# A change to a kernel

A Trainium2 kernel in Tile. Each change is traced through the code before it is run; then its result is given, and at the end why.

## The inputs

From the reference program:

~~~python
D_MODEL = 1024
BATCH = 1
SEQ = 512
DEPTH = 1
MEM_LEN = 256
EPS = 1e-6
CONV_WIDTH = 4
SSD_EXPAND = 2
SSD_WIDTH = SSD_EXPAND * D_MODEL
SSD_HEAD_DIM = 64
SSD_HEADS = SSD_WIDTH // SSD_HEAD_DIM
SSD_GROUPS = 4
SSD_STATE = 128
SSD_CHUNK = 128
SSD_CONV_CH = SSD_WIDTH + 2 * SSD_GROUPS * SSD_STATE
LRU_WIDTH = 3 * D_MODEL // 2
LRU_BLOCKS = 16
LRU_BLOCK = LRU_WIDTH // LRU_BLOCKS
LRU_C = 8.0
MEM_HEADS = 4
MEM_HEAD_DIM = D_MODEL // MEM_HEADS
N_BRANCH = 3
SPLIT_POINTS = (
    SSD_WIDTH,
    SSD_WIDTH + SSD_CONV_CH,
    SSD_WIDTH + SSD_CONV_CH + SSD_HEADS,
    SSD_WIDTH + SSD_CONV_CH + SSD_HEADS + LRU_WIDTH,
    SSD_WIDTH + SSD_CONV_CH + SSD_HEADS + 2 * LRU_WIDTH,
    SSD_WIDTH + SSD_CONV_CH + SSD_HEADS + 2 * LRU_WIDTH + D_MODEL,
)
IN_WIDTH = SSD_WIDTH + SSD_CONV_CH + SSD_HEADS + 2 * LRU_WIDTH + D_MODEL + N_BRANCH * D_MODEL
kernel_name = "hybrid_ssd_rglru_memxattn_gated_block"
_first_inputs = setup_inputs
~~~

The reference program's inputs, by name, type and shape:

~~~text
x: float32 [1, 512, 1024]
mem: float32 [1, 256, 1024]
norm_g: float32 [1, 1024]
w_in: float32 [1, 1024, 12320]
ssd_conv_w: float32 [1, 4, 3072]
ssd_conv_b: float32 [1, 3072]
ssd_dt_bias: float32 [1, 32]
ssd_a_log: float32 [1, 32]
ssd_d: float32 [1, 32]
ssd_norm_g: float32 [1, 4, 512]
lru_conv_w: float32 [1, 4, 1536]
lru_conv_b: float32 [1, 1536]
lru_w_a: float32 [1, 16, 96, 96]
lru_b_a: float32 [1, 16, 96]
lru_w_x: float32 [1, 16, 96, 96]
lru_b_x: float32 [1, 16, 96]
lru_lambda: float32 [1, 1536]
mem_norm_g: float32 [1, 1024]
w_kv: float32 [1, 1024, 2048]
w_br_ssd: float32 [1, 2048, 1024]
w_br_lru: float32 [1, 1536, 1024]
w_br_mem: float32 [1, 1024, 1024]
w_out: float32 [1, 1024, 1024]
final_g: float32 [1024]
~~~

## The kernel

This version passes the check below. Parts that the changes do not touch are left out, as marked.

~~~python
from contextlib import ExitStack, nullcontext
import concourse.bass as bass
import concourse.tile as tile
from concourse import mybir
from concourse._compat import with_exitstack
F32 = mybir.dt.float32
F32R = mybir.dt.float32r
BF16 = mybir.dt.bfloat16
AF = mybir.ActivationFunctionType
ALU = mybir.AluOpType
AX = mybir.AxisListType
PSUM = bass.MemoryType.PSUM
DRAM = bass.MemoryType.DRAM
P = 128
S = 512
D = 1024
KD = D // P
NCH = S // P
EPS = 1e-6
GROUPS = 4
HPG = 8
GCH = 512
MEM = 256
BLK = 96
OFF_Z = 0
OFF_XS = 2048
OFF_B = 4096
OFF_C = 4608
OFF_DT = 5120
OFF_LG = 5152
OFF_LX = 6688
OFF_Q = 8224
OFF_G = 9248
class WeightStream:
    def __init__(self, nc, raw_pool, w_pool, ahead, raw_ahead, lo_engines):
# ... lines 36 to 40 left out
        self.lo_engines = lo_engines
        self.raws = []
        self.subs = []
        self.raw_tiles = {}
        self.pairs = {}
        self.lo_now = None
        self.lo_of = {}
        self.n_raw = 0
        self.behind = nullcontext
        self.n_sub = 0
        self.n_used = 0
    def add_cols(self, src, c0, n):
        if n == 0:
            return
        width = P * n
        r = len(self.raws)
        self.raws.append((src[:, c0:c0 + width].rearrange("(k p) c -> p k c", p=P), KD, width))
        for s in range(n):
            self.lo_of[len(self.subs)] = self.lo_now
            self.subs.append((r, KD, P, slice(0, KD), slice(s * P, (s + 1) * P)))
    def add_rows(self, src, r0, rows, c0):
        k = rows // P
        r = len(self.raws)
        self.raws.append((src[r0:r0 + rows, c0:c0 + 512].rearrange("(k p) c -> p k c", p=P), k, 512))
        for s in range(k // 2):
            self.subs.append((r, 2, 512, slice(2 * s, 2 * s + 2), slice(0, 512)))
    def add_branch(self, src, r0, rows, c0):
        k = rows // P
        r = len(self.raws)
        self.raws.append((src[r0:r0 + rows, c0:c0 + 512].rearrange("(k p) c -> p k c", p=P), k, 512))
        for s in range(2):
            self.lo_of[len(self.subs)] = self.lo_now
            self.subs.append((r, k, 256, slice(0, k), slice(s * 256, (s + 1) * 256)))
    def _load(self, upto):
        while self.n_raw <= min(upto, len(self.raws) - 1):
            src, k, w = self.raws[self.n_raw]
            t = self.raw_pool.tile([P, k * w], F32, tag="raw", name=f"raw{self.n_raw}")
            v = t.rearrange("p (k c) -> p k c", k=k)
            self.nc.sync.dma_start(v, src)
            self.raw_tiles[self.n_raw] = v
            self.n_raw += 1
    def advance(self, upto):
        while self.n_sub <= min(upto, len(self.subs) - 1):
            i = self.n_sub
            r, k, w, ks, cs = self.subs[i]
            self._load(r + self.raw_ahead)
            src = self.raw_tiles[r][:, ks, cs]
            hi = self.w_pool.tile([P, k * w], F32R, tag="whi", name=f"whi{i}").rearrange("p (k c) -> p k c", k=k)
            lo = self.w_pool.tile([P, k * w], F32R, tag="wlo", name=f"wlo{i}").rearrange("p (k c) -> p k c", k=k)
            with self.behind() if i < 4 else nullcontext():
                self.nc.scalar.copy(hi, src)
            lo_engine = self.lo_of.get(i) or self.lo_engines[i % len(self.lo_engines)]
            lo_engine.tensor_sub(lo, src, hi)
            self.pairs[i] = (hi, lo)
            self.n_sub += 1
    def next(self):
        i = self.n_used
        self.n_used += 1
        self.advance(i + self.ahead)
        return self.pairs.pop(i)
class Order:
    def __init__(self):
        self.items = []
        self.t = 0.0
    def at(self, key, fn):
        self.items.append((key, len(self.items), fn))
    def pe(self, length, fn):
        self.at(self.t, fn)
        self.t += length
        return self.t
    def emit(self):
        for _, _, fn in sorted(self.items, key=lambda it: it[:2]):
            fn()
def spread(a_units, b_steps, part=1.0):
    na, nb = len(a_units), len(b_steps)
    done = 0
    for i, u in enumerate(a_units):
        u()
        want = min(nb, int((i + 1) * nb / (na * part) + 1e-6))
        while done < want:
            b_steps[done]()
            done += 1
    while done < nb:
        b_steps[done]()
        done += 1
# ... lines 126 to 133 left out
):
    nc = tc.nc
    x2, mem2, out2 = x[0], mem[0], out[0]
    w_in2, w_kv2 = w_in[0], w_kv[0]
    w_ssd2, w_lru2, w_mem2, w_out2 = w_br_ssd[0], w_br_lru[0], w_br_mem[0], w_out[0]
    cp = ctx.enter_context(tc.tile_pool(name="consts", bufs=1))
    hp = ctx.enter_context(tc.tile_pool(name="hT", bufs=1))
    rawp = ctx.enter_context(tc.tile_pool(name="rawp", bufs=2))
    wp = ctx.enter_context(tc.tile_pool(name="wp", bufs=3))
    accp = ctx.enter_context(tc.tile_pool(name="accp", bufs=1))
    ssd_ctx = ctx.enter_context(ExitStack())
    sc = ssd_ctx.enter_context(tc.tile_pool(name="ssdc", bufs=1))
    pp = ctx.enter_context(tc.tile_pool(name="pp", bufs=1, space=PSUM))
    dp = ctx.enter_context(tc.tile_pool(name="dp", bufs=1, space=DRAM))
    V, A, G, T = nc.vector, nc.scalar, nc.gpsimd, nc.tensor
    def ps(tag, bufs=1):
        ps.n += 1
        return pp.tile([P, 512], F32, tag=tag, name=f"{tag}{ps.n}", bufs=bufs)
    ps.n = 0
    ws = WeightStream(nc, rawp, wp, 2, 1, [G, G, V])
    ident = cp.tile([P, P], F32, name="ident")
    tri = sc.tile([P, P], F32, name="tri")
    sel = sc.tile([P, P], F32, name="sel")
# ... lines 157 to 162 left out
    ones = sc.tile([1, P], F32, name="ones")
    G.memset(ones, 1.0)
    hTh = hp.tile([P, KD, S], F32R, tag="hTh", name="hTh")
    hTl = hp.tile([P, KD, S], F32R, tag="hTl", name="hTl")
    def split(hi, lo, src, lo_engine):
        first = A.copy(hi, src)
        lo_engine.tensor_sub(lo, src, hi)
        return first
    def norm_setup(pool, g_row, tagp):
        gb = pool.tile([P, D], F32, tag="gb", name=f"{tagp}gb")
        nc.sync.dma_start(gb, g_row.partition_broadcast(P))
        return [gb[:, 0:512], gb[:, 512:1024]]
    def norm_load(pool, src2, c, tagp, bufs):
        xt = pool.tile([P, D], F32, tag="xt", name=f"{tagp}x{c}", bufs=bufs)
        nc.sync.dma_start(xt, src2[c * P:(c + 1) * P, :])
        return xt
    def norm_chunk(pool, xt, gb, c, dst_h, dst_l, tagp, tags, meanwhile=None):
        junk = pool.tile([P, D], BF16, tag="junk", name=f"{tagp}j{c}")
        st = pool.tile([P, 3], F32, tag="st", name=f"{tagp}st{c}", bufs=4)
        A.activation(junk, xt, AF.Square, accum_out=st[:, 0:1])
# ... lines 183 to 189 left out
        for kk in range(2):
            pt = ps(tags[kk % len(tags)])
            for j in range(4):
                k = kk * 4 + j
# ... lines 194 to 199 left out
    mhalf = cp.tile([P, 1], F32, name="mhalf")
    G.memset(mhalf, -0.5)
    par1 = sc.tile([P, 120], F32, name="par1")
    par2 = cp.tile([P, 72], F32, name="par2")
    parb = cp.tile([BLK, 32], F32, name="parb")
    nparb = cp.tile([BLK, 16], F32, name="nparb")
    dbc = sc.tile([P, 32], F32, name="dbc")
    nega = sc.tile([P, 32], F32, name="nega")
    dtb = sc.tile([P, 32], F32, name="dtb")
    cvec = cp.tile([P, 12], F32, name="cvec")
    cneg = cp.tile([P, 12], F32, name="cneg")
    acs = sc.tile([P, P], F32, name="acs")
    dtq = sc.tile([P, P], F32, name="dtq")
    dec = sc.tile([P, P], F32, name="dec")
    cdb = sc.tile([P, P], F32, name="cdb")
    ea = sc.tile([P, P], F32, name="ea")
    acs_d = dp.tile([P, P], F32, name="acs_d")
    def softplus(pool, dst, src, n, tagp):
        ax = pool.tile([P, n], F32, tag="sp1", name=f"{tagp}1")
        V.scalar_tensor_tensor(ax, src, -1.0, src, op0=ALU.mult, op1=ALU.max)
        e = pool.tile([P, n], F32, tag="sp2", name=f"{tagp}2")
        A.activation(e, ax, AF.Exp, scale=-1.0)
        r = pool.tile([P, n], F32, tag="sp3", name=f"{tagp}3")
        V.tensor_scalar_add(ax, e, 2.0)
        V.reciprocal(r, ax)
        z = pool.tile([P, n], F32, tag="sp4", name=f"{tagp}4")
        V.tensor_mul(z, e, r)
        w = pool.tile([P, n], F32, tag="sp5", name=f"{tagp}5")
# ... lines 228 to 231 left out
        V.scalar_tensor_tensor(r, r, 1.0, z, op0=ALU.add, op1=ALU.mult)
        V.tensor_scalar_max(e, src, 0.0)
        V.scalar_tensor_tensor(dst, r, 2.0, e, op0=ALU.mult, op1=ALU.add)
    def mm3(dst, pairs):
        n = len(pairs)
        for i, (lh, ll, rh, rl) in enumerate(pairs):
            T.matmul(dst, lhsT=lh, rhs=rh, start=(i == 0), stop=False)
            T.matmul(dst, lhsT=lh, rhs=rl, start=False, stop=False)
            T.matmul(dst, lhsT=ll, rhs=rh, start=False, stop=(i == n - 1))
    def proj(tag="pj", bufs=4):
        hi, lo = ws.next()
        pt = ps(tag, bufs)
        mm3(pt, [(hi[:, k, :], lo[:, k, :], hTh[:, k, :], hTl[:, k, :]) for k in range(KD)])
        return pt
    def rows_proj(lhs, nchunk, nk):
        pts = [ps("pj", 4) for _ in range(nchunk)]
        for kk in range(nk // 2):
            hi, lo = ws.next()
            for k2 in range(2):
                k = 2 * kk + k2
                lh, ll = lhs(k)
                for c in range(nchunk):
                    sl = slice(c * P, (c + 1) * P)
                    first, last = k == 0, k == nk - 1
                    T.matmul(pts[c], lhsT=lh[:, sl], rhs=hi[:, k2, :], start=first, stop=False)
# ... lines 257 to 259 left out
    def conv(acc, pt, wcol, bcol):
        A.activation(acc, pt, AF.Identity, scale=wcol(3), bias=bcol)
        for t in (2, 1, 0):
            k = 3 - t
            V.scalar_tensor_tensor(acc[:, k:S], pt[:, 0:S - k], wcol(t), acc[:, k:S],
                                   op0=ALU.mult, op1=ALU.add)
    def silu2(dst, src, pool, name):
        t = pool.tile([P, S], F32, tag="sil", name=name, bufs=2)
        A.activation(t, src, AF.Tanh, scale=0.5)
        V.scalar_tensor_tensor(dst, t, 1.0, src, op0=ALU.add, op1=ALU.mult)
    merged = accp.tile([P, KD, S], F32, name="merged")
    def spec_group(g, branch=None):
        ws.add_cols(w_in2, OFF_B + g * P, 1)
        ws.add_cols(w_in2, OFF_C + g * P, 1)
        ws.add_cols(w_in2, OFF_XS + g * GCH, 2)
        if branch is not None:
            spec_branch(w_ssd2, branch * GCH, GCH)
        ws.add_cols(w_in2, OFF_XS + g * GCH + 256, 2)
        if g > 0:
            for r in range(2):
                ws.add_rows(w_in2, r * 512, 512, OFF_Z + g * GCH)
    def spec_branch(w, r0, rows):
        for i in range(2):
            ws.add_branch(w, r0, rows, i * 512)
    def spec_gate(b, i0=0, i1=4):
        for i in range(i0, i1):
            ws.add_cols(w_in2, OFF_G + b * D + i * 256, 2)
    def spec_lru(off, u):
        ws.add_cols(w_in2, off + u * 384, 2)
        ws.add_cols(w_in2, off + u * 384 + 256, 1)
    spec_group(0)
    for g in range(GROUPS - 1):
        spec_group(g + 1, g - 1 if g > 0 else None)
    spec_gate(0, 0, 2)
    spec_branch(w_ssd2, 2 * GCH, GCH)
    spec_gate(0, 2, 4)
    ws.add_cols(w_in2, OFF_LX, 2)
    spec_branch(w_ssd2, 3 * GCH, GCH)
    ws.add_cols(w_in2, OFF_LX + 256, 1)
    for u in range(4):
        if u == 0:
            ws.lo_now = V
            spec_gate(1, 0, 2)
        else:
            ws.lo_now = G
            spec_branch(w_lru2, (u - 1) * 384, 384)
        ws.lo_now = V
        spec_lru(OFF_LG, u)
        if u < 3:
            spec_lru(OFF_LX, u + 1)
    spec_gate(1, 2, 4)
    ws.lo_now = G
    spec_branch(w_lru2, 3 * 384, 384)
    ws.lo_now = None
    for i in range(4):
        ws.add_cols(w_in2, OFF_Q + i * 256, 2)
    for i in range(2):
        for j in range(2):
            ws.add_cols(w_kv2, (2 * i + j) * 256, 2)
        for r in range(2):
            ws.add_rows(w_kv2, r * 512, 512, D + i * 512)
    spec_gate(2)
    for i in range(4):
        ws.add_cols(w_mem2, i * 256, 2)
    for r in range(2):
        ws.add_rows(w_out2, r * 512, 512, 0)
    with tc.tile_pool(name="dtc", bufs=1, side="right") as p1, \
            tc.tile_pool(name="ph0", bufs=1, reuse_waits="tile") as p0:
        xts, zw = [], []
        xts.append(norm_load(p0, x2, 0, "h", 4))
        grow = p0.tile([1, D], F32, name="grow")
        nc.scalar.dma_start(grow, norm_g[0].rearrange("(o d) -> o d", o=1))
# ... lines 332 to 335 left out
        for r in range(4):
            zr = p0.tile([P, 2, 512], F32, tag="zr", name=f"zr{r}", bufs=4)
            nc.sync.dma_start(zr, w_in2[r * 256:(r + 1) * 256, OFF_Z:OFF_Z + 512].rearrange("(k p) c -> p k c", p=P))
            zw.append(zr)
            if r < 3:
                xts.append(norm_load(p0, x2, r + 1, "h", 4))
        zhl = []
        def z0_split(r):
            zh = p0.tile([P, 2, 512], F32R, tag="zh", name=f"zh{r}", bufs=4)
            zl = p0.tile([P, 2, 512], F32R, tag="zl", name=f"zl{r}", bufs=4)
            split(zh, zl, zw[r], G)
            zhl.append((zh, zl))
        def z0_mm(c, r):
            zh, zl = zhl[r]
            sl = slice(c * P, (c + 1) * P)
            for k2 in range(2):
                k = 2 * r + k2
                T.matmul(zps[c], lhsT=hTh[:, k, sl], rhs=zh[:, k2, :], start=(k == 0), stop=False)
                T.matmul(zps[c], lhsT=hTh[:, k, sl], rhs=zl[:, k2, :], start=False, stop=False)
                T.matmul(zps[c], lhsT=hTl[:, k, sl], rhs=zh[:, k2, :], start=False, stop=(k == KD - 1))
        ordered = {mybir.EngineType.PE, mybir.EngineType.DVE, mybir.EngineType.Activation, mybir.EngineType.Pool}
        with tc.manual_schedule(engines=ordered):
            for c in range(NCH):
# ... lines 359 to 361 left out
                for r in range(c + 1):
                    z0_mm(c, r)
        ws.behind = lambda: tc.issue_after(last.ins)
        rest = ctx.enter_context(ExitStack())
        rest.enter_context(ws.behind())
        for c in range(NCH):
            silu2(merged[:, 4 + c, :], zps[c], p0, f"slz0_{c}")
        wdt = p1.tile([P, KD, 32], F32, name="wdt")
        nc.sync.dma_start(wdt, w_in2[:, OFF_DT:OFF_DT + 32].rearrange("(k p) c -> p k c", p=P))
        raw1 = p1.tile([120, P], F32, name="raw1")
        nc.sync.dma_start(raw1[0:96], ssd_conv_w[0].rearrange("t (j p) -> (t j) p", p=P))
        nc.sync.dma_start(raw1[96:120], ssd_conv_b[0].rearrange("(j p) -> j p", p=P))
        raw2 = p1.tile([72, P], F32, name="raw2")
        nc.sync.dma_start(raw2[0:48], lru_conv_w[0].rearrange("t (j p) -> (t j) p", p=P))
        nc.sync.dma_start(raw2[48:60], lru_conv_b[0].rearrange("(j p) -> j p", p=P))
        nc.sync.dma_start(raw2[60:72], lru_lambda[0].rearrange("(j p) -> j p", p=P))
        raw3 = p1.tile([32, BLK], F32, name="raw3")
        nc.sync.dma_start(raw3[0:16], lru_b_a[0])
        nc.sync.dma_start(raw3[16:32], lru_b_x[0])
        nc.sync.dma_start(dbc, ssd_d[0].partition_broadcast(P))
        nc.sync.dma_start(nega, ssd_a_log[0].partition_broadcast(P))
        nc.sync.dma_start(dtb, ssd_dt_bias[0].partition_broadcast(P))
        pt = ps("st")
        T.transpose(pt[:, 0:120], raw1, ident[:120, :120])
# ... lines 386 to 394 left out
        wd2 = p1.tile([P, KD, 64], F32R, name="wd2")
# ... lines 396 to 403 left out
        dtT = p1.tile([64, S], F32, name="dtT")
# ... lines 405 to 409 left out
        dtx = p1.tile([P, P], F32, name="dtx")
# ... lines 411 to 413 left out
        dtv = p1.tile([P, P], F32, name="dtv")
        softplus(p1, dtv, dtx, P, "sd")
        V.tensor_scalar_mul(dtq, dtv, 0.25)
        da = p1.tile([P, P], F32, name="da")
# ... lines 418 to 425 left out
        acsT = p1.tile([P, P], F32, name="acsT")
        V.tensor_copy(acsT, pt[:, P:2 * P])
        nc.sync.dma_start(acs_d, acsT)
        tot = p1.tile([P, P], F32, name="tot")
        V.tensor_copy(tot, pt[:, 0:P])
# ... lines 431 to 434 left out
        negl = p1.tile([P, 12], F32, name="negl")
        V.tensor_scalar_mul(negl, par2[:, 60:72], -1.0)
        spl = p1.tile([P, 12], F32, name="spl")
# ... lines 438 to 441 left out
    def chunk_heads(t, c, g):
        return t[:, c * 32 + g * HPG:c * 32 + (g + 1) * HPG].unsqueeze(2).to_broadcast([P, HPG, 64])
    def heads(ap):
        return ap.rearrange("p (h d) -> p h d", h=HPG)
    def branch_units(acc, first, yh, yl, nk):
        units = []
        pair = {}
        def unit(ct):
            if ct % 2 == 0:
                pair["w"] = ws.next()
            hi, lo = pair["w"]
            cs = slice((ct % 2) * P, (ct % 2 + 1) * P)
            pt = ps("pj", 4)
            mm3(pt, [(hi[:, k, cs], lo[:, k, cs], yh[:, k, :], yl[:, k, :]) for k in range(nk)])
            if first:
                A.copy(acc[:, ct, :], pt)
            else:
                V.tensor_add(acc[:, ct, :], pt, acc[:, ct, :])
# ... lines 460 to 462 left out
    def gate_units(tb):
        def unit(ct):
            pt = proj()
            A.activation(tb[:, ct, :], pt, AF.Tanh, scale=0.5)
        return [lambda ct=ct: unit(ct) for ct in range(KD)]
    with tc.tile_pool(name="ssd", bufs=1, reuse_waits="tile") as sp, tc.tile_pool(name="tb0", bufs=1, side="right", reuse_waits="tile") as tbp:
        tb = tbp.tile([P, KD, S], F32, name="tb_ssd")
        env = {0: {"z%d" % c: merged[:, 4 + c, :] for c in range(NCH)}}
        def conv_unit(g, kind, i):
            e = env.setdefault(g, {})
            j = {"xs": g * 4 + i, "B": 16 + g, "C": 20 + g}[kind]
            pt = proj()
            acc = sp.tile([P, S], F32, tag="acc", name=f"cv_{kind}{g}_{i}", bufs=2)
            conv(acc, pt, lambda t: par1[:, t * 24 + j:t * 24 + j + 1], par1[:, 96 + j:97 + j])
            o = sp.tile([P, S], F32, tag=kind, name=f"{kind}{g}_{i}", bufs={"xs": 8, "B": 1, "C": 1}[kind])
            silu2(o, acc, sp, f"sl_{kind}{g}_{i}")
            e[kind + str(i)] = o
        def z_unit(g):
            e = env[g]
            pts = rows_proj(lambda k: (hTh[:, k, :], hTl[:, k, :]), NCH, KD)
            for c in range(NCH):
                zt = sp.tile([P, S], F32, tag="z", name=f"z{g}_{c}", bufs=4)
                silu2(zt, pts[c], sp, f"slz{g}_{c}")
                e["z%d" % c] = zt
        def proj_units(g):
            return ([lambda: conv_unit(g, "B", 0), lambda: conv_unit(g, "C", 0)]
                    + [lambda i=i: conv_unit(g, "xs", i) for i in range(4)]
                    + ([lambda: z_unit(g)] if g > 0 else []))
        def st_prep(g):
# ... lines 492 to 496 left out
            bh = sp.tile([P, S], F32R, tag="bh", name=f"bh{g}")
            bl = sp.tile([P, S], F32R, tag="bl", name=f"bl{g}")
            split(bh, bl, pt, V)
            ch = sp.tile([P, S], F32R, tag="ch", name=f"ch{g}")
            cl = sp.tile([P, S], F32R, tag="cl", name=f"cl{g}")
            split(ch, cl, cT, G)
            pc = ps("yd")
# ... lines 504 to 506 left out
            cbm = sp.tile([P, NCH, P], F32, tag="cbm", name=f"cbm{g}")
            V.tensor_mul(cbm, pc.rearrange("p (c l) -> p c l", c=NCH),
                         tri.unsqueeze(1).to_broadcast([P, NCH, P]))
            gb = sp.tile([P, GCH], F32, tag="gbs", name=f"gbs{g}")
            nc.sync.dma_start(gb, ssd_norm_g[0, g].partition_broadcast(P))
            e.update(bh=bh, bl=bl, ch=ch, cl=cl, cbm=cbm, gb=gb)
            e["yh"] = sp.tile([P, 4, S], F32R, tag="yTh", name=f"yTh{g}")
            e["yl"] = sp.tile([P, 4, S], F32R, tag="yTl", name=f"yTl{g}")
        def st_m(g, c):
            e = env[g]
            m = sp.tile([P, HPG, P], F32, tag="m", name=f"m{g}_{c}", bufs=2)
            r0 = c * 32 + g * HPG
            nc.sync.dma_start(m, acs_d[r0:r0 + HPG, :].rearrange("h l -> (h l)").partition_broadcast(P))
            for h in range(HPG):
                V.tensor_scalar(m[:, h, :], m[:, h, :], acs[:, r0 + h:r0 + h + 1], 0.0,
                                op0=ALU.subtract, op1=ALU.min)
            A.activation(m, m, AF.Exp)
            V.tensor_mul(m, m, e["cbm"][:, c, :].unsqueeze(1).to_broadcast([P, HPG, P]))
            e["m%d" % c] = m
        def st_x(g, c):
# ... lines 527 to 530 left out
            xdt = sp.tile([P, S], F32, tag="xdt", name=f"xdt{g}_{c}", bufs=2)
            V.tensor_mul(heads(xdt), heads(pt), chunk_heads(dtq, c, g))
            dxs = sp.tile([P, S], F32, tag="dxs", name=f"dxs{g}_{c}")
# ... lines 534 to 536 left out
            if c < NCH - 1:
                xdd = sp.tile([P, S], F32, tag="xdd", name=f"xdd{g}_{c}")
                V.tensor_mul(heads(xdd), heads(xdt), chunk_heads(dec, c, g))
                xh = sp.tile([P, S], F32R, tag="xddh", name=f"xddh{g}_{c}")
                xl = sp.tile([P, S], F32R, tag="xddl", name=f"xddl{g}_{c}")
# ... lines 542 to 545 left out
                prev = sp.tile([P, S], F32, tag="prev", name=f"prev{g}_{c}", bufs=2)
# ... lines 547 to 552 left out
                ph = sp.tile([P, S], F32R, tag="prevh", name=f"prevh{g}_{c}")
                pl = sp.tile([P, S], F32R, tag="prevl", name=f"prevl{g}_{c}")
                split(ph, pl, prev, V)
                e["ph%d" % c], e["pl%d" % c] = ph, pl
        def st_y(g, c):
            e = env[g]
            sl = slice(c * P, (c + 1) * P)
            if c > 0:
                po = ps("yo")
                mm3(po, [(e["ch"][:, sl], e["cl"][:, sl], e["ph%d" % (c - 1)], e["pl%d" % (c - 1)])])
            pd = ps("yd")
# ... lines 564 to 566 left out
            y = sp.tile([P, S], F32, tag="y", name=f"y{g}_{c}", bufs=2)
# ... lines 568 to 573 left out
            junk = sp.tile([P, S], BF16, tag="junk", name=f"jk{g}_{c}")
            st = sp.tile([P, 2], F32, tag="st", name=f"st{g}_{c}", bufs=2)
            A.activation(junk, y, AF.Square, accum_out=st[:, 0:1])
            V.tensor_scalar(st[:, 1:2], st[:, 0:1], 1.0 / GCH, 16.0 * EPS, op0=ALU.mult, op1=ALU.add)
            rs = sp.tile([P, 1], F32, tag="rs", name=f"rs{g}_{c}", bufs=2)
# ... lines 579 to 581 left out
        def st_t(g, c):
            e = env[g]
            pt = ps("tr")
            for j in range(4):
                T.transpose(pt[:, j * P:(j + 1) * P], e["y%d" % c][:, j * P:(j + 1) * P], ident)
            sl = slice(c * P, (c + 1) * P)
            split(e["yh"][:, :, sl], e["yl"][:, :, sl], pt.rearrange("p (a b) -> p a b", a=4), V)
        def ssd_steps(g):
            return [lambda: st_prep(g),
                    lambda: st_m(g, 0), lambda: st_x(g, 0),
                    lambda: st_m(g, 1), lambda: st_y(g, 0), lambda: st_x(g, 1),
                    lambda: st_m(g, 2), lambda: st_t(g, 0), lambda: st_y(g, 1), lambda: st_x(g, 2),
                    lambda: st_m(g, 3), lambda: st_t(g, 1), lambda: st_y(g, 2), lambda: st_x(g, 3),
                    lambda: st_t(g, 2), lambda: st_y(g, 3),
                    lambda: st_t(g, 3)]
        spread(proj_units(0), [])
        for g in range(GROUPS):
            br = []
            if g > 0:
                e = env[g - 1]
                br = branch_units(merged, g == 1, e["yh"], e["yl"], 4)
            a = proj_units(g + 1) if g < GROUPS - 1 else gate_units(tb)
            a = a[:4] + br + a[4:]
            spread(a, ssd_steps(g), 0.8 if g < GROUPS - 1 else 0.6)
        lx0 = [proj("st", 1), proj("yo", 1)]
        e = env[GROUPS - 1]
# ... lines 608 to 613 left out
    with tc.tile_pool(name="lru", bufs=1, reuse_waits="tile") as lp, tc.manual_schedule():
        acc_l = lp.tile([P, KD, S], F32, name="acc_l")
        tb = lp.tile([P, KD, S], F32, name="tb_lru")
        lenv = {u: {"y": 0} for u in range(4)}
        o = Order()
        PROJ, HALF, BLOCK = 5.45, 2.05, 1.36
        pieces = [(b, max(b * BLK, t * P), min((b + 1) * BLK, (t + 1) * P))
                  for b in range(4) for t in range(3)
                  if max(b * BLK, t * P) < min((b + 1) * BLK, (t + 1) * P)]
        def lx(u, j):
            e = lenv[u]
            jj = u * 3 + j
            def pe():
                e["p%d" % j] = proj()
            if u == 0 and j < 2:
                e["p%d" % j] = lx0[j]
                end = o.t
            else:
                end = o.pe(PROJ, pe)
            def first():
                if j == 0:
                    e["x"] = lp.tile([P, 3, 2, S], F32R, tag="x", name=f"lx{u}")
                e["xc%d" % j] = lp.tile([P, S], F32, tag="xc", name=f"xc{u}_{j}", bufs=3)
                A.activation(e["xc%d" % j], e["p%d" % j], AF.Identity, scale=par2[:, 36 + jj:37 + jj],
                             bias=par2[:, 48 + jj:49 + jj])
            def tap(t):
                k = 3 - t
                xc = e["xc%d" % j]
                V.scalar_tensor_tensor(xc[:, k:S], e["p%d" % j][:, 0:S - k], par2[:, t * 12 + jj:t * 12 + jj + 1],
                                       xc[:, k:S], op0=ALU.mult, op1=ALU.add)
            d = 3.0 * j if u == 0 and j < 2 else 0.0
            o.at(end + d + 0.1, first)
            for n, t in enumerate((2, 1, 0)):
                o.at(end + d + 0.8 + 0.75 * n, lambda t=t: tap(t))
            o.at(end + d + 3.1, lambda: A.copy(e["x"][:, j, 0, :], e["xc%d" % j]))
            o.at(end + d + 3.8, lambda: V.tensor_sub(e["x"][:, j, 1, :], e["xc%d" % j], e["x"][:, j, 0, :]))
            e["kx%d" % j] = end + d + 4.7
        def lg(u, j):
            e = lenv[u]
            def pe():
                e["q%d" % j] = proj()
            end = o.pe(PROJ, pe)
            def half():
                e["s%d" % j] = lp.tile([P, S], F32, tag="sil", name=f"slg{u}_{j}", bufs=2)
                A.activation(e["s%d" % j], e["q%d" % j], AF.Tanh, scale=0.5)
            def rest():
                e["g%d" % j] = lp.tile([P, S], F32, tag="gt", name=f"gt{u}_{j}", bufs=3)
                V.scalar_tensor_tensor(e["g%d" % j], e["s%d" % j], 1.0, e["q%d" % j], op0=ALU.add, op1=ALU.mult)
            o.at(end + 0.1, half)
            o.at(end + 0.8, rest)
            e["kg%d" % j] = end + 1.5
        def gw(u, key):
            e = lenv[u]
            def load():
                e["gw"] = lp.tile([BLK, 8, BLK], F32, tag="gw", name=f"gw{u}")
                nc.sync.dma_start(e["gw"][:, 0:4, :], lru_w_a[0, 4 * u:4 * u + 4].rearrange("n i j -> i n j"))
                nc.sync.dma_start(e["gw"][:, 4:8, :], lru_w_x[0, 4 * u:4 * u + 4].rearrange("n i j -> i n j"))
            def hi():
                e["gwh"] = lp.tile([BLK, 8, BLK], F32R, tag="gwh", name=f"gwh{u}")
                A.copy(e["gwh"], e["gw"])
            def lo():
                e["gwl"] = lp.tile([BLK, 8, BLK], F32R, tag="gwl", name=f"gwl{u}")
                G.tensor_sub(e["gwl"], e["gw"], e["gwh"])
            o.at(key, load)
            o.at(key + 5.0, hi)
            o.at(key + 5.9, lo)
        def gather(u, b, key):
            e = lenv[u]
            def dma():
                e["b%d" % b] = lp.tile([BLK, 2, S], F32R, tag="b96", name=f"b96{u}_{b}", bufs=2)
                for (bb, lo, hi) in pieces:
                    if bb == b:
                        t = lo // P
                        nc.sync.dma_start(e["b%d" % b][lo - b * BLK:hi - b * BLK].bitcast(F32),
                                          e["x"][lo - t * P:hi - t * P, t].bitcast(F32))
            tiles = sorted({lo // P for (bb, lo, hi) in pieces if bb == b})
            o.at(max([key] + [e["kx%d" % t] for t in tiles]), dma)
        def blk(u, b):
            e = lenv[u]
            n = 4 * u + b
            def pe():
                x = e["b%d" % b]
                for kind, g0, tag in (("r", 0, ("st", "tr")[b % 2]), ("i", 4, ("yo", "yd")[b % 2])):
                    e[kind + "p%d" % b] = ps(tag)[:BLK, :]
                    mm3(e[kind + "p%d" % b], [(e["gwh"][:, g0 + b, :], e["gwl"][:, g0 + b, :], x[:, 0, :], x[:, 1, :])])
            end = o.pe(BLOCK, pe)
            def r_abs():
                e["g%db" % b] = lp.tile([BLK, 2, S], F32, tag="g96", name=f"g96{u}_{b}", bufs=2)
                e["ta%d" % b] = lp.tile([BLK, S], F32, tag="ta", name=f"ta{u}_{b}")
                A.activation(e["ta%d" % b], e["rp%d" % b], AF.Abs, bias=parb[:, n:n + 1])
            def r_low():
                A.activation(e["g%db" % b][:, 0, :], e["rp%d" % b], AF.Relu, scale=-1.0, bias=nparb[:, n:n + 1])
            def r_exp():
                A.activation(e["g%db" % b][:, 0, :], e["g%db" % b][:, 0, :], AF.Exp, scale=-1.0)
            def i_tanh():
                A.activation(e["g%db" % b][:, 1, :], e["ip%d" % b], AF.Tanh, scale=0.5, bias=parb[:, 16 + n:17 + n])
            def r_mul():
                g = e["g%db" % b][:, 0, :]
                V.scalar_tensor_tensor(g, e["ta%d" % b], 1.0, g, op0=ALU.add, op1=ALU.mult)
            def back():
                if b == 0:
                    e["ri"] = lp.tile([P, 3, 2, S], F32, tag="ri", name=f"ri{u}")
                for (bb, lo, hi) in pieces:
                    if bb == b:
                        t = lo // P
                        nc.sync.dma_start(e["ri"][lo - t * P:hi - t * P, t], e["g%db" % b][lo - b * BLK:hi - b * BLK])
            o.at(end - 0.5, r_abs)
            o.at(end + 0.1, r_low)
            o.at(end + 0.8, lambda: A.activation(e["ta%d" % b], e["ta%d" % b], AF.Tanh, scale=0.5))
            o.at(end + 1.4, r_exp)
            o.at(end + 2.0, i_tanh)
            o.at(end + 2.1, r_mul)
            o.at(end + 3.0, back)
            e["kb%d" % b] = end + 7.6
            return end
        def states(u):
            e = lenv[u]
            def i_mul(j):
                i = e["ri"][:, j, 1, :]
                V.scalar_tensor_tensor(i, i, 1.0, e["xc%d" % j], op0=ALU.add, op1=ALU.mult)
            def th_tanh(j):
                jj = u * 3 + j
                if j == 0:
                    e["th"] = lp.tile([P, 3, S], F32, tag="th", name=f"th{u}")
                A.activation(e["th"][:, j, :], e["ri"][:, j, 0, :], AF.Tanh, scale=cneg[:, jj:jj + 1])
            def a_exp(j):
                jj = u * 3 + j
                A.activation(e["ri"][:, j, 0, :], e["ri"][:, j, 0, :], AF.Exp, scale=cvec[:, jj:jj + 1])
            def a_sq(j):
                e["sq%d" % j] = lp.tile([P, S], F32, tag="sil", name=f"sq{u}_{j}", bufs=2)
                A.activation(e["sq%d" % j], e["ri"][:, j, 0, :], AF.Square)
            def th_mul(j):
                t = e["th"][:, j, :]
                V.scalar_tensor_tensor(t, e["sq%d" % j], 1.0, t, op0=ALU.add, op1=ALU.mult)
            def b_mul(j):
                i = e["ri"][:, j, 1, :]
                V.tensor_mul(i, i, e["th"][:, j, :])
            def scan(j):
                V.tensor_tensor_scan(e["th"][:, j, :], e["ri"][:, j, 0, :], e["ri"][:, j, 1, :], 0.0,
                                     op0=ALU.mult, op1=ALU.add)
            def y_mul(j):
                V.scalar_tensor_tensor(e["ri"][:, j, 1, :], e["th"][:, j, :], 0.25, e["g%d" % j],
                                       op0=ALU.mult, op1=ALU.mult)
            def y_hi(j):
                if j == 0:
                    e["yh"] = lp.tile([P, 3, S], F32R, tag="yh", name=f"lyh{u}")
                    e["yl"] = lp.tile([P, 3, S], F32R, tag="yl", name=f"lyl{u}")
                A.copy(e["yh"][:, j, :], e["ri"][:, j, 1, :])
            def y_lo(j):
                V.tensor_sub(e["yl"][:, j, :], e["ri"][:, j, 1, :], e["yh"][:, j, :])
                e["y"] += 1
            for j in range(3):
                t = e["kb%d" % (j + 1)]
                for d, fn in ((0.0, i_mul), (0.0, th_tanh), (0.7, a_exp), (1.4, a_sq), (2.1, th_mul)):
                    o.at(t + d, lambda fn=fn, j=j: fn(j))
            o.at(t + 2.8, lambda: A.activation(e["th"], e["th"], AF.Sqrt))
            t += 5.6
            for j in range(3):
                o.at(t + 3.0 * j, lambda j=j: b_mul(j))
                o.at(t + 3.0 * j + 0.7, lambda j=j: scan(j))
                y = max(t + 3.0 * (j + 1) + 0.75, e["kg%d" % j])
                o.at(y, lambda j=j: y_mul(j))
                o.at(y + 0.8, lambda j=j: y_hi(j))
                o.at(y + 1.5, lambda j=j: y_lo(j))
        def branch(u, after):
            e = lenv[u]
            pair = {}
            def pe(ct):
                assert e["y"] == 3
                if ct % 2 == 0:
                    pair["w"] = ws.next()
                hi, lo = pair["w"]
                cs = slice((ct % 2) * P, (ct % 2 + 1) * P)
                pair[ct] = ps("pj", 4)
                mm3(pair[ct], [(hi[:, k, cs], lo[:, k, cs], e["yh"][:, k, :], e["yl"][:, k, :]) for k in range(3)])
            def add(ct):
                if u == 0:
                    A.copy(acc_l[:, ct, :], pair[ct])
                else:
                    V.tensor_add(acc_l[:, ct, :], pair[ct], acc_l[:, ct, :])
            for ct in range(KD):
                end = o.pe(HALF, lambda ct=ct: pe(ct))
                o.at(end + 0.1, lambda ct=ct: add(ct))
                after(ct, end)
        gps = {}
        def gate(ct):
            def pe():
                gps[ct] = proj()
            end = o.pe(PROJ, pe)
            o.at(end + 0.1, lambda: A.activation(tb[:, ct, :], gps[ct], AF.Tanh, scale=0.5))
        gw(0, o.t)
        for j in range(3):
            lx(0, j)
        ends = {}
        for u in range(4):
            if u == 0:
                gather(u, 0, 0.0)
                gather(u, 1, 0.0)
                for b, g in enumerate((0, 1, 2, 3)):
                    gate(g)
                    if b == 0:
                        continue
                    end = blk(u, b - 1)
                    if b < 3:
                        gather(u, b + 1, end + 0.1)
            else:
                gather(u, 0, 0.0)
                gather(u, 1, 0.0)
                def after(ct, end, u=u):
                    if ct % 2:
                        end = blk(u, ct // 2)
                        if ct // 2 < 2:
                            gather(u, ct // 2 + 2, end + 0.1)
                branch(u - 1, after)
            for j in range(3):
                lg(u, j)
                if u == 0 and j == 0:
                    blk(u, 3)
            states(u)
            if u < 3:
                gw(u + 1, o.t)
                for j in range(3):
                    lx(u + 1, j)
        for ct in range(4, KD):
            gate(ct)
        def out_ct(ct, end):
            def fn():
                V.scalar_tensor_tensor(acc_l[:, ct, :], tb[:, ct, :], 1.0, acc_l[:, ct, :], op0=ALU.add, op1=ALU.mult)
                G.tensor_add(merged[:, ct, :], merged[:, ct, :], acc_l[:, ct, :])
            o.at(end + 0.9, fn)
        branch(3, out_ct)
        o.emit()
    with tc.tile_pool(name="att", bufs=1, reuse_waits="tile") as ap, ExitStack() as ctx2:
        tb = ap.tile([P, KD, S], F32, tag="tbx", name="tb_mem")
        kh = ap.tile([P, KD, MEM], F32R, tag="kh", name="kh")
        kl = ap.tile([P, KD, MEM], F32R, tag="kl", name="kl")
        vh = ap.tile([P, 2, D], F32R, tag="vh", name="vh")
        vl = ap.tile([P, 2, D], F32R, tag="vl", name="vl")
        qenv = {}
        def q_unit(t):
            pt = proj()
            if t % 2 == 0:
                qenv["h%d" % (t // 2)] = (ap.tile([P, 2, S], F32R, tag="qyh", name=f"qh{t}", bufs=4),
                                          ap.tile([P, 2, S], F32R, tag="qyl", name=f"ql{t}", bufs=4))
            qh, ql = qenv["h%d" % (t // 2)]
            split(qh[:, t % 2, :], ql[:, t % 2, :], pt, V)
        mTh = ap.tile([P, KD, MEM], F32R, name="mTh")
        mTl = ap.tile([P, KD, MEM], F32R, name="mTl")
        with tc.tile_pool(name="memp", bufs=1, reuse_waits="tile") as norm_p:
# ... lines 863 to 870 left out
        def k_unit(kt):
            hi, lo = ws.next()
            pt = ps("pj", 4)
            mm3(pt[:, 0:MEM], [(hi[:, k, :], lo[:, k, :], mTh[:, k, :], mTl[:, k, :]) for k in range(KD)])
            split(kh[:, kt, :], kl[:, kt, :], pt[:, 0:MEM], V)
        def v_unit(i):
            pts = rows_proj(lambda k: (mTh[:, k, :], mTl[:, k, :]), 2, KD)
            for m in range(2):
                sl = slice(i * 512, (i + 1) * 512)
                split(vh[:, m, sl], vl[:, m, sl], pts[m], V)
        for kt in range(4):
            k_unit(kt)
        v_unit(0)
        with tc.tile_pool(name="att2", bufs=1, reuse_waits="tile") as bp:
            ys = []
            def att_step(h, cc):
                qh, ql = qenv["h%d" % h]
                if cc == 0:
                    qenv["p%d" % h] = (bp.tile([P, 2, S], F32R, tag="pTh", name=f"pTh{h}"),
                                       bp.tile([P, 2, S], F32R, tag="pTl", name=f"pTl{h}"))
                pTh, pTl = qenv["p%d" % h]
                pt = ps(("st", "yo")[cc])
                for i in range(2):
                    sl = slice((2 * cc + i) * P, (2 * cc + i + 1) * P)
                    mm3(pt[:, i * MEM:(i + 1) * MEM],
                        [(qh[:, d, sl], ql[:, d, sl], kh[:, 2 * h + d, :], kl[:, 2 * h + d, :]) for d in range(2)])
                st = bp.tile([P, 4, 2], F32, tag="ast", name=f"ast{h}_{cc}", bufs=2)
                V.reduce_max(st[:, 0, :], pt.rearrange("p (i m) -> p i m", i=2), axis=AX.X)
                V.tensor_scalar_mul(st[:, 1, :], st[:, 0, :], -0.0625)
                pr = bp.tile([P, 2, MEM], F32, tag="pr", name=f"pr{h}_{cc}", bufs=2)
                for i in range(2):
                    A.activation(pr[:, i, :], pt[:, i * MEM:(i + 1) * MEM], AF.Exp, scale=0.0625,
                                 bias=st[:, 1, i:i + 1], accum_out=st[:, 2, i:i + 1])
                V.reciprocal(st[:, 3, :], st[:, 2, :])
# ... lines 905 to 907 left out
                for m in range(2):
                    for i in range(2):
                        o = (2 * m + i) * P
                        T.transpose(ptr[:, o:o + P], pr[:, i, m * P:(m + 1) * P], ident)
                sl = slice(cc * 2 * P, (cc + 1) * 2 * P)
                split(pTh[:, :, sl], pTl[:, :, sl], ptr.rearrange("p (m s) -> p m s", m=2), V)
            def av_step(h):
                pTh, pTl = qenv["p%d" % h]
                yh = ap.tile([P, 2, S], F32R, tag="qyh", name=f"myh{h}", bufs=4)
                yl = ap.tile([P, 2, S], F32R, tag="qyl", name=f"myl{h}", bufs=4)
                ys.append((yh, yl))
                for d in range(2):
                    t = 2 * h + d
                    pt = ps("pj", 4)
                    dsl = slice(t * P, (t + 1) * P)
                    mm3(pt, [(vh[:, m, dsl], vl[:, m, dsl], pTh[:, m, :], pTl[:, m, :]) for m in range(2)])
                    split(yh[:, d, :], yl[:, d, :], pt, V)
# ... lines 925 to 930 left out
            for ct in range(KD):
                hi, lo = ws.next()
                pt = ps("pj", 4)
                mm3(pt, [(hi[:, k, :], lo[:, k, :], ys[k // 2][0][:, k % 2, :], ys[k // 2][1][:, k % 2, :])
# ... lines 935 to 937 left out
                if ct % 4 == 0:
                    mhl.append(tuple(ap.tile([P, 4, S], F32R, tag=t, name=f"m{t}{ct}")
# ... lines 940 to 942 left out
        op = ctx2.enter_context(tc.tile_pool(name="outp", bufs=1, reuse_waits="tile"))
        xr = ap.tile([P, NCH, D], F32, tag="tbx", name="xr")
        nc.sync.dma_start(xr, x2.rearrange("(c p) d -> p c d", p=P))
        gb = op.tile([P, D], F32, name="fgb")
        nc.sync.dma_start(gb, final_g.partition_broadcast(P))
        stats = [op.tile([P, 4], F32, name=f"ost{c}") for c in range(NCH)]
        def half_done(c, i, pt):
            xc, st = xr[:, c, i * 512:(i + 1) * 512], stats[c]
            V.scalar_tensor_tensor(xc, pt, 0.5, xc, op0=ALU.mult, op1=ALU.add)
            junk = op.tile([P, 512], BF16, tag="junk", name=f"oj{c}_{i}")
            A.activation(junk, xc, AF.Square, accum_out=st[:, 0:1])
            if i == 0:
                V.tensor_scalar(st[:, 1:2], st[:, 0:1], 1.0 / D, EPS, op0=ALU.mult, op1=ALU.add)
            else:
                V.scalar_tensor_tensor(st[:, 2:3], st[:, 0:1], 1.0 / D, st[:, 1:2], op0=ALU.mult, op1=ALU.add)
                G.tensor_tensor(st[:, 3:4], st[:, 2:3], mhalf, op=ALU.pow)
            V.tensor_mul(xc, xc, gb[:, i * 512:(i + 1) * 512])
        pts = rows_proj(lambda k: tuple(m[:, k % 4, :] for m in mhl[k // 4]), NCH, KD)
        woh = hp.tile([P, KD, 512], F32R, tag="hTh", name="woh")
        wol = hp.tile([P, KD, 512], F32R, tag="hTl", name="wol")
        for r in range(2):
            wr = rawp.tile([P, 2048], F32, tag="raw", name=f"rawo{r}").rearrange("p (k c) -> p k c", k=4)
            nc.sync.dma_start(wr, w_out2[r * 512:(r + 1) * 512, 512:1024].rearrange("(k p) c -> p k c", p=P))
            for i, en in ((0, G), (1, V)):
                k2 = slice(4 * r + 2 * i, 4 * r + 2 * i + 2)
                split(woh[:, k2, :], wol[:, k2, :], wr[:, 2 * i:2 * i + 2, :], en)
        for c in range(NCH):
            half_done(c, 0, pts[c])
        for c in range(NCH):
            sl = slice(c * P, (c + 1) * P)
            pt = ps("pj", 4)
            mm3(pt, [(mhl[k // 4][0][:, k % 4, sl], mhl[k // 4][1][:, k % 4, sl], woh[:, k, :], wol[:, k, :])
# ... lines 975 to 980 left out
_INS = ['x', 'mem', 'norm_g', 'w_in', 'ssd_conv_w', 'ssd_conv_b', 'ssd_dt_bias', 'ssd_a_log', 'ssd_d',
        'ssd_norm_g', 'lru_conv_w', 'lru_conv_b', 'lru_w_a', 'lru_b_a', 'lru_w_x', 'lru_b_x',
        'lru_lambda', 'mem_norm_g', 'w_kv', 'w_br_ssd', 'w_br_lru', 'w_br_mem', 'w_out', 'final_g']
_OUTS = [((1, 512, 1024), 'float32')]
def kernel(**inputs):
# ... lines 986 to 992 left out
    for name in _INS:
        a = _np.ascontiguousarray(inputs[name])
        arrays[f"in_{name}_dram"] = a
        args.append(nc.dram_tensor(f"in_{name}_dram", a.shape, _mybir.dt.from_np(a.dtype), kind="ExternalInput").ap())
    for i, (shape, dtype) in enumerate(_OUTS):
        dt = _mybir.dt.from_np(_np.dtype(dtype))
        args.append(nc.dram_tensor(f"out_{i}_dram", shape, dt, kind="ExternalOutput").ap())
# ... lines 1000 to 1004 left out
~~~

## The check

Each version is built for the chip and then run in the instruction-level simulator with its race detector on. The run must end, and the outputs must be finite and agree with the reference within bounds. A version can fail by a data race, a semaphore race, a deadlock, NaN or inf, wrong values, a read of memory that it has not written, or a refusal by the build. The simulator fills memory that was never written with NaN and refuses most reads of bytes that still belong to an earlier tile. Tile gives a tile its slot at its first write; tiles of one tag take their slots in the order in which the code first writes them, while other ready work may be reordered; a deadlock over slots is found when the kernel is built.

## Change 1, to the kernel above

~~~diff
--- before.py
+++ after.py
@@ -58,6 +58,12 @@
         for s in range(n):
             self.lo_of[len(self.subs)] = self.lo_now
             self.subs.append((r, KD, P, slice(0, KD), slice(s * P, (s + 1) * P)))
+    def add_two(self, src, c0, c1):
+        r = len(self.raws)
+        self.raws.append(([src[:, c:c + P].rearrange("(k p) c -> p k c", p=P) for c in (c0, c1)], KD, 2 * P))
+        for s in range(2):
+            self.lo_of[len(self.subs)] = self.lo_now
+            self.subs.append((r, KD, P, slice(0, KD), slice(s * P, (s + 1) * P)))
     def add_rows(self, src, r0, rows, c0):
         k = rows // P
         r = len(self.raws)
@@ -76,7 +82,11 @@
             src, k, w = self.raws[self.n_raw]
             t = self.raw_pool.tile([P, k * w], F32, tag="raw", name=f"raw{self.n_raw}")
             v = t.rearrange("p (k c) -> p k c", k=k)
-            self.nc.sync.dma_start(v, src)
+            if isinstance(src, list):
+                for i, part in enumerate(src):
+                    self.nc.sync.dma_start(v[:, :, i * P:(i + 1) * P], part)
+            else:
+                self.nc.sync.dma_start(v, src)
             self.raw_tiles[self.n_raw] = v
             self.n_raw += 1
     def advance(self, upto):
@@ -304,9 +314,12 @@
             ws.lo_now = G
             spec_branch(w_lru2, (u - 1) * 384, 384)
         ws.lo_now = V
-        spec_lru(OFF_LG, u)
         if u < 3:
-            spec_lru(OFF_LX, u + 1)
+            ws.add_two(w_in2, OFF_LG + u * 384, OFF_LX + (u + 1) * 384)
+            ws.add_cols(w_in2, OFF_LG + u * 384 + 128, 2)
+            ws.add_cols(w_in2, OFF_LX + (u + 1) * 384 + 128, 2)
+        else:
+            spec_lru(OFF_LG, u)
     spec_gate(1, 2, 4)
     ws.lo_now = G
     spec_branch(w_lru2, 3 * 384, 384)
@@ -688,7 +701,7 @@
                                           e["x"][lo - t * P:hi - t * P, t].bitcast(F32))
             tiles = sorted({lo // P for (bb, lo, hi) in pieces if bb == b})
             o.at(max([key] + [e["kx%d" % t] for t in tiles]), dma)
-        def blk(u, b):
+        def blk(u, b, lag=0.0):
             e = lenv[u]
             n = 4 * u + b
             def pe():
@@ -717,14 +730,14 @@
                     if bb == b:
                         t = lo // P
                         nc.sync.dma_start(e["ri"][lo - t * P:hi - t * P, t], e["g%db" % b][lo - b * BLK:hi - b * BLK])
-            o.at(end - 0.5, r_abs)
-            o.at(end + 0.1, r_low)
-            o.at(end + 0.8, lambda: A.activation(e["ta%d" % b], e["ta%d" % b], AF.Tanh, scale=0.5))
-            o.at(end + 1.4, r_exp)
-            o.at(end + 2.0, i_tanh)
-            o.at(end + 2.1, r_mul)
-            o.at(end + 3.0, back)
-            e["kb%d" % b] = end + 7.6
+            o.at(end + lag - 0.5, r_abs)
+            o.at(end + lag + 0.1, r_low)
+            o.at(end + lag + 0.8, lambda: A.activation(e["ta%d" % b], e["ta%d" % b], AF.Tanh, scale=0.5))
+            o.at(end + lag + 1.4, r_exp)
+            o.at(end + lag + 2.0, i_tanh)
+            o.at(end + lag + 2.1, r_mul)
+            o.at(end + lag + 3.0, back)
+            e["kb%d" % b] = end + lag + 8.2
             return end
         def states(u):
             e = lenv[u]
@@ -767,14 +780,14 @@
                 for d, fn in ((0.0, i_mul), (0.0, th_tanh), (0.7, a_exp), (1.4, a_sq), (2.1, th_mul)):
                     o.at(t + d, lambda fn=fn, j=j: fn(j))
             o.at(t + 2.8, lambda: A.activation(e["th"], e["th"], AF.Sqrt))
-            t += 5.6
+            t += 4.8
             for j in range(3):
                 o.at(t + 3.0 * j, lambda j=j: b_mul(j))
                 o.at(t + 3.0 * j + 0.7, lambda j=j: scan(j))
-                y = max(t + 3.0 * (j + 1) + 0.75, e["kg%d" % j])
+                y = max(t + 3.0 * (j + 1) + 2.5, e["kg%d" % j])
                 o.at(y, lambda j=j: y_mul(j))
-                o.at(y + 0.8, lambda j=j: y_hi(j))
-                o.at(y + 1.5, lambda j=j: y_lo(j))
+                o.at(y + 2.0, lambda j=j: y_hi(j))
+                o.at(y + 3.0, lambda j=j: y_lo(j))
         def branch(u, after):
             e = lenv[u]
             pair = {}
@@ -809,13 +822,14 @@
             if u == 0:
                 gather(u, 0, 0.0)
                 gather(u, 1, 0.0)
-                for b, g in enumerate((0, 1, 2, 3)):
-                    gate(g)
-                    if b == 0:
-                        continue
-                    end = blk(u, b - 1)
-                    if b < 3:
-                        gather(u, b + 1, end + 0.1)
+                gate(0)
+                gate(1)
+                gather(u, 2, blk(u, 0) + 0.1)
+                gate(2)
+                gather(u, 3, blk(u, 1) + 0.1)
+                blk(u, 2, 2.8)
+                gate(3)
+                blk(u, 3)
             else:
                 gather(u, 0, 0.0)
                 gather(u, 1, 0.0)
@@ -825,15 +839,18 @@
                         if ct // 2 < 2:
                             gather(u, ct // 2 + 2, end + 0.1)
                 branch(u - 1, after)
-            for j in range(3):
-                lg(u, j)
-                if u == 0 and j == 0:
-                    blk(u, 3)
-            states(u)
             if u < 3:
                 gw(u + 1, o.t)
+                lg(u, 0)
+                lx(u + 1, 0)
+                lg(u, 1)
+                lg(u, 2)
+                lx(u + 1, 1)
+                lx(u + 1, 2)
+            else:
                 for j in range(3):
-                    lx(u + 1, j)
+                    lg(u, j)
+            states(u)
         for ct in range(4, KD):
             gate(ct)
         def out_ct(ct, end):
~~~

### Trace

1. The diff in order.
   - `add_two`: one raw entry holding a list of two 128-column sources, and two subs (tag "raw").
   - `_load`: for a list, one DMA per part into `v[:, :, i*P:(i+1)*P]`.
   - Specification: for u<3, LG(u,0) with LX(u+1,0), then LG 1,2, then LX 1,2.
   - `blk`: a `lag` added to seven keys; `kb` goes from +7.6 to +8.2 (tags "ta", "g96", "ri").
   - `states`: `t += 4.8`; the y keys move to +2.5, +2.0, +3.0 (tags "yh", "yl", "ri").
   - u=0: blk(0,1) and blk(0,2) become adjacent, blk(0,3) moves before the lg units.
   - Loop tail: `gw(u + 1)` earlier, lg and lx interleaved, `states` called last ("xc", "x", "gt", "sil", "gw*", "b96", "pj").

2. Does the raw tile hold both parts, and does every sub read written bytes? The tile is `[P, k * w]` = 8*256 = 2048 fp32 = 8 KiB, the same as `add_rows` (4*512). The parts fill columns 0:128 and 128:256 of each k, and subs 0 and 1 read exactly those. Each source is `[128, 8, 128]`, matching its destination view. `lo_of` is set at `len(self.subs)` before the append. Raw r+1 reuses the slot of r-1, whose subs were all issued before `_load(r + 1)`. Both writes precede the hi copy in program order, which Tile turns into waits.

3. Do weights leave the stream in the order of use? `Order.emit` sorts by key, and PE keys rise strictly.
   - u=0: the stream gives LX 2, gates 0-3, LG(0,0), LX(1,0), LG(0,1), LG(0,2), LX(1,1), LX(1,2). PE takes lx(0,2), gate 0-3, lg 0, lx 0, lg 1, lg 2, lx 1, lx 2: equal. `blk` takes nothing from the stream.
   - u=1,2: the branch weights come first, then the same six; `branch(u - 1)` precedes them.
   - u=3: branch 2, LG 0-2, gates 4-7, branch 3, on both sides.
   - Columns: `OFF_LG + u * 384 + 128` with n=2 covers j=1,2. Equal throughout.

4. Keys for u=0. lx(0,2) ends at 5.45, gate0 10.90, gate1 16.35, blk0 17.71, gate2 23.16, blk1 24.52, blk2 25.88, gate3 31.33, blk3 32.69. `kx` is 4.7, 7.7, 10.15. Gathers: b0 4.7, b1 7.7, b2 17.81, b3 24.62. "b96" has two slots: b2 takes b0's after blk0's PE key 16.35, and b3 takes b1's after blk1's 23.16. blk2 (24.52) and blk3 (31.33) read after their gathers. Each reuse follows the last reader.

5. Do the adjacent blk1 and blk2 collide on the single "ta"? blk1: r_abs 24.02, r_low 24.62, Exp 25.92, i_tanh 26.52, r_mul 26.62, back 27.52. blk2 with lag works from 28.68: r_abs 28.18, r_mul 30.78, back 31.68. blk3: r_abs 32.19, r_low 32.79, back 35.69. "ta" is free at 26.62 and 30.78, before 28.18 and 32.19. "g96" for blk2 needs blk0's back (20.71), for blk3 blk1's (27.52). The lag closes this.

6. PSUM: blk2 writes "st"/"yo" at 24.52, while blk0's last read is i_tanh at 19.71. blk3 writes "tr"/"yd" at 31.33; blk1's last is 26.52. blk0 writes at 16.35, after `lx0`'s last tap at 5.3. The Trainium skill's PSUM page says two engines on one bank and quadrant collide even at different addresses; these are separate bank tiles whose reuse Tile orders. "pj" has four slots: branch ct3 may reuse lx(1,2)'s tile; with t0=65.39 ct3's key is 72.9, and the last tap is 67.69.

7. Does `gw(u + 1)` overwrite gate weights still in use? For u=0 the load is at 32.69, hi 37.69, lo 38.59; the last user of gwh0/gwl0 is blk3 at 31.33. For u>=1, relative to t0, blk3's PE is at 20.48 and gw starts at 21.84. Already read.

8. The earlier lx(u+1,0) against "xc" (three slots) and "x" (one). u=0: lg0 ends 38.14, lx(1,0) 43.59, lg1 49.04, lg2 54.49, lx(1,1) 59.94, lx(1,2) 65.39. xc0_j is last read by `i_mul` at kb1 32.72, kb2 36.88, kb3 40.89; the new first writes are at 43.69, 60.04, 65.49. x1 is first written at 46.69, after gather(0,3) at 24.62. For u=1,2, relative to t0: blk ends at 5.46(b+1), so kb is 19.12, 24.58, 30.04, and lx(u+1,0) ends 32.74. First xc write 32.84, after 19.12; the others at 49.19 and 54.64. x is first written at 35.84, after gather 3 at 11.02. No reader is left behind.

9. The next unit's gathers: b0 at 37.44 reads x slice 0, written at 35.84 and 36.54, and takes b(u,2)'s slot, read at 15.02. b1 at 53.79 needs slice 1, finished by 52.89, and takes b(u,3)'s slot, read at 20.48. Next blk0's PE is at 54.54+4.10 = 58.64. Written under the right names first.

10. Do the new `states` keys keep their internal order? u=0: backs at 20.71, 27.52, 31.68, 35.69 precede the kb keys. The last th_mul is 42.99, Sqrt 43.69, b_mul from 45.69, scan(2) 52.39, y keys 51.19, 54.19, 57.19; scan(0) at 46.39 precedes y0. kg is 39.64, 50.54, 55.99, so each g is written before y_mul. hi comes 2.0 and lo 3.0 after y_mul; the last lo is 60.19. u=1,2 (relative): Sqrt 32.84, y 40.34, 43.34, 46.34, last lo 49.34; kg2 = 45.14.

11. `assert e["y"] == 3`: branch(0) starts at 65.39, after 60.19. u=1,2: 54.54 after 49.34. u=3: lg ends 38.19, four gates reach 59.99, last lo 49.34. The assertion holds. "ri" for u=1 is first written at 65.39+5.46+3.0 = 73.85, after 60.19; "th" at 84.51, after y_mul 57.19; "yh"/"yl" at 105.73+2 or so, after the branch ends at 85.87 less blk3's 1.36 adjustments. That last figure is rough; exactly, branch(0)'s last PE key is t0+18.43 = 83.82, and the first y_hi of u=1 is t0+42.34 = 107.73.

12. "sil", two slots, shared by slg and sq. u=0 first writes: sq0 34.12 (read 34.82), slg0 38.24 (38.94), sq1 38.28 (38.98), sq2 42.29 (42.99), slg1 49.14, slg2 54.59. sq1 reuses sq0's released slot, sq2 slg0's. At most two live. u=1: 20.52, 25.98, 27.39, 31.44, 38.29, 43.74, each spent after 0.7. "gt" of u=1 is first written at 93.48, after y_mul.

13. Could the queues cycle? In every case above, a slot's last reader and each operand's writer were emitted before the waiter, so waits point backwards in one global order. The weight pool has three slots and look-ahead 2: sub i+2 takes the slot of i-1, whose matmuls precede `next`. Parts of `__init__` are left out and do not decide this.

14. Forecast: no fault emerges. The riskiest access is blk(0,2)'s write of "ta" right after blk(0,1), closed by `blk(u, 2, 2.8)`; next is x{u+1} written before `states(u)` ends, closed because x's last readers are gathers emitted by then. A pass is expected.

Verdict before the run: it passes the check (chance of passing: 91 in 100).

### Result

The version passed the check. It also gave the right result on a Trainium2 chip.

## Why change 1 passed

A near version deadlocked:

~~~text
DeadlockException: Deadlock detected!
Tile ta0_2_4030 (needed by I-4031, InstActivation from kernel.py::716) is waiting for a slot of tag 'ta' of pool 'lru' (bufs=1); all of that tag's slots are held by ta0_1_4015.
Tile yd190_4077 (needed by I-4078, InstMatmult from kernel.py::248) is waiting for a slot of tag 'yd' of pool 'pp' (bufs=1); all of that tag's slots are held by yd185_4009.
If the tiles on a line above must be live at the same time, raise bufs= for their tag or give some of them another tag.
  line 1017, in kernel: with _tile.TileContext(nc, schedule_with_timeline_sim=True) as tc:
~~~

From that version to this one:

~~~diff
--- before.py
+++ after.py
@@ -702,5 +702,5 @@
             tiles = sorted({lo // P for (bb, lo, hi) in pieces if bb == b})
             o.at(max([key] + [e["kx%d" % t] for t in tiles]), dma)
-        def blk(u, b):
+        def blk(u, b, lag=0.0):
             e = lenv[u]
             n = 4 * u + b
@@ -731,12 +731,12 @@
                         t = lo // P
                         nc.sync.dma_start(e["ri"][lo - t * P:hi - t * P, t], e["g%db" % b][lo - b * BLK:hi - b * BLK])
-            o.at(end - 0.5, r_abs)
-            o.at(end + 0.1, r_low)
-            o.at(end + 0.8, lambda: A.activation(e["ta%d" % b], e["ta%d" % b], AF.Tanh, scale=0.5))
-            o.at(end + 1.4, r_exp)
-            o.at(end + 2.0, i_tanh)
-            o.at(end + 2.1, r_mul)
-            o.at(end + 3.0, back)
-            e["kb%d" % b] = end + 8.2
+            o.at(end + lag - 0.5, r_abs)
+            o.at(end + lag + 0.1, r_low)
+            o.at(end + lag + 0.8, lambda: A.activation(e["ta%d" % b], e["ta%d" % b], AF.Tanh, scale=0.5))
+            o.at(end + lag + 1.4, r_exp)
+            o.at(end + lag + 2.0, i_tanh)
+            o.at(end + lag + 2.1, r_mul)
+            o.at(end + lag + 3.0, back)
+            e["kb%d" % b] = end + lag + 8.2
             return end
         def states(u):
@@ -828,5 +828,5 @@
                 gate(2)
                 gather(u, 3, blk(u, 1) + 0.1)
-                blk(u, 2)
+                blk(u, 2, 2.8)
                 gate(3)
                 blk(u, 3)
~~~

The deciding place is the pair blk(0,1) and blk(0,2), now adjacent on PE, sharing one "ta" slot (pool "lru" has `bufs=1`). blk(0,1) ends at 24.52, so its Exp, `i_tanh` and `r_mul` have keys 25.92, 26.52 and 26.62. blk(0,2) ends at 25.88. With lag 2.8 its `r_abs` has key 28.18, after `r_mul`, the last reader of ta0_1. The line `blk(u, 2, 2.8)` keeps this right.

The near version has no lag, so `r_abs` of blk(0,2) has key 25.38. Inside `tc.manual_schedule()` it stands on ScalarE before blk(0,1)'s Exp. It waits for ta0_1, whose release needs `r_mul`; `r_mul` needs that Exp, which is queued behind the waiter. This is the first line: ta0_2 waits for ta0_1. On the second line, yd190 is likely the PSUM tile of blk(0,3), waiting for blk(0,1)'s, which `i_tanh` at 26.52 cannot read because it too is behind.

The rule comes from the code and the message: on a manually ordered engine, a first write waiting for a slot must stand after whatever its release needs. In the kernel before the change, a gate or lg unit of 5.45, or two branch units, lay between consecutive blks.

The trace in hindsight. Step 5 decided it: it recounted `r_mul` at 26.62 against `r_abs` at 28.18 and named the lag as what closes the gap, and step 14 ranked that access riskiest. One loose phrase is in step 11: "the branch ends at 85.87 less blk3's 1.36 adjustments". The end of ct 7 is 65.39 + 20.48 = 85.87, already before blk3's 1.36; the step itself then uses 83.82, which is right. The pass settles the "pj", "sil", "b96" and assertion doubts for this order. Step 13 noted that parts of `__init__` are left out, and its count rests on the printed `wp` depth and look-ahead.

To carry over. When keyed steps of a manually ordered schedule are packed closer, compute, for each tag with one slot, the key of the next tile's first write against the keys of everything its predecessor's last read depends on, on the same engine above all.
